# A change to a kernel

A Trainium2 kernel in Tile. Each change is traced through the code before it is run; then its result is given, and at the end why.

## The inputs

From the reference program:

~~~python
D_MODEL = 2048
BATCH = 1
SEQ = 256
DEPTH = 1
HGRN_WIDTH = D_MODEL // 2
HGRN_HEAD_DIM = 128
HGRN_HEADS = HGRN_WIDTH // HGRN_HEAD_DIM
CHUNK = 64
ATTN_WIDTH = D_MODEL - HGRN_WIDTH
ATTN_HEAD_DIM = 128
ATTN_HEADS = ATTN_WIDTH // ATTN_HEAD_DIM
ATTN_KV_HEADS = 2
KV_WIDTH = ATTN_KV_HEADS * ATTN_HEAD_DIM
WINDOW = 128
ATTN_BLOCK = 128
KEY_SPAN = ATTN_BLOCK + 2 * WINDOW
REL_BUCKETS = 32
REL_MAX_DIST = 128
D_FF = 5632
EPS = 1e-6
NEG_INF = -1e30
IN_SPLITS = (HGRN_WIDTH, HGRN_WIDTH, HGRN_WIDTH, HGRN_WIDTH, HGRN_WIDTH, ATTN_WIDTH, KV_WIDTH, KV_WIDTH)
IN_COLS = sum(IN_SPLITS)
kernel_name = "hymba_hgrn2_swa_macaron_sandwich"
_drawn_inputs = setup_inputs
def setup_inputs(seed: int = 0) -> dict:
    key = jax.random.key(seed)
    ks = jax.random.split(key, 20)
    f32 = jnp.float32
    def w(k, shape, fan_in):
        return jax.random.normal(k, shape, f32) * fan_in ** -0.5
    def gain(k, shape):
        return 1.0 + 0.02 * jax.random.normal(k, shape, f32)
    return {
        "x": jax.random.normal(ks[0], (BATCH, SEQ, D_MODEL), f32),
        "pre_norm_ffn1": gain(ks[1], (DEPTH, D_MODEL)),
        "post_norm_ffn1": gain(ks[2], (DEPTH, D_MODEL)),
        "w_ffn1_gate_up": w(ks[3], (DEPTH, D_MODEL, 2 * D_FF), D_MODEL),
        "w_ffn1_down": w(ks[4], (DEPTH, D_FF, D_MODEL), D_FF),
        "pre_norm_mix": gain(ks[5], (DEPTH, D_MODEL)),
        "post_norm_mix": gain(ks[6], (DEPTH, D_MODEL)),
        "w_mix_in": w(ks[7], (DEPTH, D_MODEL, IN_COLS), D_MODEL),
        "hgrn_lower_bounds_fwd": 0.1 * jax.random.normal(ks[8], (DEPTH + 1, HGRN_WIDTH), f32),
        "hgrn_lower_bounds_bwd": 0.1 * jax.random.normal(ks[9], (DEPTH + 1, HGRN_WIDTH), f32),
        "hgrn_out_norm": gain(ks[10], (DEPTH, HGRN_WIDTH)),
        "attn_sink": 0.5 * jax.random.normal(ks[11], (DEPTH, ATTN_HEADS), f32),
        "w_mix_out": w(ks[12], (DEPTH, HGRN_WIDTH + ATTN_WIDTH, D_MODEL), HGRN_WIDTH + ATTN_WIDTH),
        "pre_norm_ffn2": gain(ks[13], (DEPTH, D_MODEL)),
        "post_norm_ffn2": gain(ks[14], (DEPTH, D_MODEL)),
        "w_ffn2_gate_up": w(ks[15], (DEPTH, D_MODEL, 2 * D_FF), D_MODEL),
        "w_ffn2_down": w(ks[16], (DEPTH, D_FF, D_MODEL), D_FF),
        "rel_bias_table": 0.5 * jax.random.normal(ks[17], (REL_BUCKETS, ATTN_HEADS), f32),
    }
def setup_inputs(seed=0):
    import zlib
    import numpy as np
    out = dict(_drawn_inputs(seed))
    spreads = {}
    factors = {'post_norm_ffn1': 3.557,
     'post_norm_mix': 3.98,
     'hgrn_out_norm': 11.974,
     'attn_sink': 86.2,
     'pre_norm_ffn2': 17.918,
     'post_norm_ffn2': 96.523,
     'rel_bias_table': 2.712}
    for name, (base, spread) in spreads.items():
        noise = np.random.default_rng([zlib.crc32(name.encode()), seed]).standard_normal(out[name].shape)
        drawn = base * np.exp(spread * noise) if base else spread * noise
        out[name] = __import__('jax').numpy.asarray(drawn.astype(out[name].dtype))
    for name, factor in factors.items():
        out[name] = (out[name] * factor).astype(out[name].dtype)
    return out
~~~

## The kernel

This version passes the check below. Parts that the changes do not touch are left out, as marked.

~~~python
import math
from contextlib import ExitStack
import numpy as np
import concourse.bass as bass
import concourse.tile as tile
from concourse import mybir
from concourse.masks import make_identity
from concourse._compat import with_exitstack
F32 = mybir.dt.float32
F32R = mybir.dt.float32r
U8 = mybir.dt.uint8
I32 = mybir.dt.int32
BF16 = mybir.dt.bfloat16
AF = mybir.ActivationFunctionType
ALU = mybir.AluOpType
AX = mybir.AxisListType
P = 128
D = 2048
T = 256
DFF = 5632
KT = D // P
EPS = 1e-6
NEG = -1e30
CHUNK = 64
HEADS = 8
HD = 128
WINDOW = 128
REL_BUCKETS = 32
REL_MAX_DIST = 128
REL_W = 512
@with_exitstack
def hymba_layer_kernel(
    ctx: ExitStack,
    tc: tile.TileContext,
    x: bass.AP,
# ... lines 36 to 54 left out
    trimask: bass.AP,
    out: bass.AP,
):
    nc = tc.nc
    const = ctx.enter_context(tc.tile_pool(name="const", bufs=1))
    xp = ctx.enter_context(tc.tile_pool(name="xp", bufs=1))
    rawp = ctx.enter_context(tc.tile_pool(name="rawp", bufs=3))
    hip = ctx.enter_context(tc.tile_pool(name="hip", bufs=5))
    lop = ctx.enter_context(tc.tile_pool(name="lop", bufs=5))
    psum = ctx.enter_context(tc.tile_pool(name="psum", bufs=4, space=bass.MemoryType.PSUM))
    dram = ctx.enter_context(tc.tile_pool(name="dram", bufs=1, space=bass.MemoryType.DRAM))
    uid = [0]
    def nm(s):
        uid[0] += 1
        return f"{s}_{uid[0]}"
    def pa():
        return psum.tile([P, 512], F32, tag="pa", name=nm("pa"))
    def pb():
        return psum.tile([P, 512], F32, tag="pb", name=nm("pb"))
    def new_X():
        return xp.tile([P, 2, D], F32, tag="X", name=nm("X"))
    res = {"X": new_X()}
    def load_x(m, q, n=1):
        sl = slice(q * 512, (q + n) * 512)
        nc.sync.dma_start(res["X"][:, m, sl], x[0, m * P : (m + 1) * P, sl])
    warm = const.tile([P, 4], F32, tag="warm", name="warm")
    nc.vector.memset(warm, 0.0)
    nc.scalar.activation(warm, warm, AF.Silu)
    ident = const.tile([P, P], F32, tag="ident", name="ident")
    make_identity(nc, ident)
    ones = const.tile([P, P], F32, tag="ones", name="ones")
    nc.vector.memset(ones, 1.0)
    mhalf = const.tile([P, 4], F32, tag="mhalf", name="mhalf")
    nc.vector.memset(mhalf, -0.5)
    stat = ctx.enter_context(tc.tile_pool(name="stat", bufs=4))
    stat.tile([P, 104], F32, tag="line", name="line", bufs=1)
    def to_columns(srcs, tag, eng):
        rows = const.tile([P, P], F32, tag="rows", name=nm("rows"))
        r0 = 0
        for src in srcs:
            n = src.shape[0] // P
            eng.dma_start(rows[r0 : r0 + n, :], src.rearrange("(j p) -> j p", p=P))
            r0 += n
        cols = const.tile([P, r0], F32, tag=tag, name=tag)
        ps = pb()
        nc.tensor.transpose(ps[:, :r0], rows[:r0, :], ident[:r0, :r0])
        nc.vector.tensor_copy(cols, ps[:, :r0])
        return cols
    idle = stat.tile([P, 512], BF16, tag="jk", name="idle", bufs=1)
    nc.vector.memset(idle, 0.0)
    def busy(n):
        bank = pb()
        for i in range(n):
            nc.tensor.matmul(bank, idle[:, 0:P], idle, start=(i == 0), stop=(i == n - 1))
    busy(5)
    gain1 = to_columns([pre_norm_ffn1[0]], "gain1", nc.sync)
    load_x(0, 0)
    busy(2)
    R = const.tile([P, T], F32, tag="R", name="R")
    scales = const.tile([P, 8], F32, tag="scales", name="scales")
    rs2, two, rest = (scales[:, 2 * i : 2 * i + 2] for i in range(3))
    def load(src, between=None):
        raw = rawp.tile([P, 2048], F32, tag="raw", name=nm("raw"))
        if len(src.shape) == 4:
            dst = raw.rearrange("p (a n b) -> p a n b", a=src.shape[1], n=src.shape[2])
            parts = [(dst[:, a], src[:, a]) for a in range(src.shape[1])]
        else:
            parts = [(raw.rearrange("p (a b) -> p a b", a=src.shape[1]), src)]
        for i, (to, of) in enumerate(parts):
            if i and between:
                between()
            nc.sync.dma_start(to, of)
        return raw
    def split_load(src, hp=hip, lp=lop, between=None, middle=None):
        return split(load(src, between), hp, lp, middle)
    def split(raw, hp=hip, lp=lop, middle=None):
        hs, ls = [], []
        for i in range(2):
            if i and middle:
                middle()
            h, l = split_half(raw, i, hp, lp)
            hs.append(h)
            ls.append(l)
        return hs, ls
    def split_half(raw, i, hp=hip, lp=lop):
        part = raw[:, i * 1024 : (i + 1) * 1024]
        h = hp.tile([P, 1024], F32R, tag="h", name=nm("h"))
        l = lp.tile([P, 1024], F32R, tag="l", name=nm("l"))
        split_act(h, l, part)
        return h, l
    def split_act(hi, lo, src):
        nc.scalar.copy(hi, src)
        nc.vector.tensor_tensor(lo, src, hi.bitcast(F32), ALU.subtract)
    def rsqrt_of(ssq, scale, eps):
        tot = stat.tile([P, 1], F32, tag="tot", name=nm("tot"))
        nc.vector.tensor_reduce(tot, ssq, axis=AX.X, op=ALU.add)
        v = stat.tile([P, 1], F32, tag="v", name=nm("v"))
        nc.vector.tensor_scalar(v, tot, scale, eps, ALU.mult, ALU.add)
        r = stat.tile([P, 1], F32, tag="r", name=nm("r"))
        nc.gpsimd.tensor_tensor(r, v, mhalf[:, 0:1], ALU.pow)
        return r
    far = {}
    shim = ctx.enter_context(tc.tile_pool(name="shim", bufs=1, side="right"))
    shim.tile([P, 104], F32, tag="shim", name="shim")
    def open_far(bufs):
        far["cm"] = tc.tile_pool(name=nm("far"), bufs=bufs, side="right", reuse_waits="tile")
        far["pool"] = far["cm"].__enter__()
    def close_far():
        far["cm"].__exit__(None, None, None)
    def new_xt():
        open_far(2)
        return [far["pool"].tile([P, 8, 2, T], F32R, tag="xt", name=nm("xt")) for _ in range(2)]
    def turn(m, q):
        bank = pa() if m == 0 else pb()
        for j in range(4):
            k = q * 4 + j
            nc.tensor.transpose(
                bank[:, j * P : (j + 1) * P], res["X"][:, m, k * P : (k + 1) * P], ident
            )
        return bank
    last = {}
    def take_views(m, q, gain, xt, bank, js=range(4)):
        for j in js:
            k = q * 4 + j
            src = bank[:, j * P : (j + 1) * P]
            hi, lo = (xt[k // 8][:, k % 8, i, m * P : (m + 1) * P] for i in range(2))
            yield src, gain[:, k : k + 1], hi, lo
    def take_hi(*a):
        for src, g, hi, lo in take_views(*a):
            last["act"] = nc.scalar.mul(hi, src, g)
    def take_lo(*a):
        for src, g, hi, lo in take_views(*a):
            nc.vector.scalar_tensor_tensor(
                lo, src, g, hi.bitcast(F32), ALU.mult, ALU.subtract
            )
    def take(*a):
        take_hi(*a)
        take_lo(*a)
    def pre_stats():
        with tc.issue_after(last["act"].ins):
            pre_stats_now()
    def pre_stats_now():
        for m in range(2):
            ssq = stat.tile([P, 4], F32, tag="ssq", name=nm("ssq"))
            for q in range(4):
                jk = stat.tile([P, 512], BF16, tag="jk", name=nm("jk"), bufs=1)
                nc.scalar.activation(
                    jk, res["X"][:, m, q * 512 : (q + 1) * 512], AF.Square, accum_out=ssq[:, q : q + 1]
                )
            r = rsqrt_of(ssq, 1.0 / D, EPS)
            last["rs2"] = nc.vector.tensor_copy(rs2[:, m : m + 1], r)
    def power_and_rest():
        for part, a, b in ((two, 0x7F800000, 0), (rest, 0x007FFFFF, 0x3F800000)):
            nc.vector.tensor_scalar(
                part.bitcast(I32), rs2.bitcast(I32), a, b, ALU.bitwise_and, ALU.bitwise_or
            )
    def spread(factor=rs2):
        ps = pb()
        for m in range(2):
            dg = stat.tile([P, P], F32, tag="dg", name=nm("dg"), bufs=2)
            nc.vector.tensor_scalar(dg, ident, factor[:, m : m + 1], None, ALU.mult)
            nc.tensor.matmul(ps[:, m * P : (m + 1) * P], ones, dg, start=True, stop=True)
        nc.vector.tensor_copy(R, ps[:, :T])
    def xcol(xt, k, part=None):
        t = xt[k // 8][:, k % 8]
        if part is None:
            return t.rearrange("p a t -> p (a t)")
        return t[:, part, :]
    def chunk_T(w, c0, kh, **kw):
        return split_load(
            w[kh * 1024 : (kh + 1) * 1024, c0 : c0 + 256].rearrange("(k p) c -> p k c", p=P),
            **kw,
        )
    def proj_T(*a, **kw):
        for _ in proj_T_pieces(*a, **kw):
            pass
    def proj_T_pieces(w, c0, xt, slot, khs=(0, 1), parts=None):
        for i, kh in enumerate(khs):
            hs, ls = parts[i] if parts else chunk_T(w, c0, kh)
            def weights(t, kk, f):
                o = (kk % 4) * 256 + f * P
                return t[kk // 4][:, o : o + P]
            def big(kk, f):
                k = kh * 8 + kk
                nc.tensor.matmul(
                    slot[f], weights(hs, kk, f), xcol(xt, k), start=(k == 0), stop=(k == KT - 1)
                )
            def small(kk, f):
                nc.tensor.matmul(
                    slot[f][:, 0:T],
                    weights(ls, kk, f),
                    xcol(xt, kh * 8 + kk, 0),
                    start=False,
                    stop=False,
                )
            pairs = [(kk, f) for kk in range(8) for f in range(2)]
            held = 2 if kh == 1 else 0
            steps = [(big, at) for at in pairs[: 16 - held]]
            steps += [(small, at) for at in pairs]
            steps += [(big, at) for at in pairs[16 - held :]]
            for n, (products, at) in enumerate(steps):
                products(*at)
                if n % 4 == 3:
                    yield
    class LeadN:
        def __init__(self, w, c0, slot):
            self.w, self.c0, self.slot = w, c0, slot
        def load(self):
            raws = [load(source_N(self.w, self.c0, 512, kc)) for kc in range(2)]
            self.parts = [split(raws[0]), ([], [])]
            self.late = raws[1]
        def more(self, i):
            for part, of in zip(self.parts[1], split_half(self.late, i)):
                part.append(of)
        def pieces(self, m, xt):
            for k in range(8):
                hs, ls = self.parts[k // 4]
                products_N(xt, self.slot, m, k, hs[k % 4 // 2], ls[k % 4 // 2], k % 2 * 512, 512)
                if k % 2:
                    yield
    def source_N(w, c0, n, kc):
        kn = 2048 // n
        return w[kc * kn * P : (kc + 1) * kn * P, c0 : c0 + n].rearrange("(k p) c -> p k c", p=P)
    def products_N(xt, slot, m, k, h, l, o, n):
        xh = xcol(xt, k, 0)[:, m * P : (m + 1) * P]
        xl = xcol(xt, k, 1)[:, m * P : (m + 1) * P]
        dst = slot[m][:, 0:n]
        nc.tensor.matmul(dst, xh, h[:, o : o + n], start=(k == 0), stop=False)
        nc.tensor.matmul(dst, xh, l[:, o : o + n], start=False, stop=False)
        nc.tensor.matmul(dst, xl, h[:, o : o + n], start=False, stop=(k == KT - 1))
    def proj_N(w, c0, n, xt, slot, k0=0):
        kn = 2048 // n
        half = kn // 2
        for kc in range(k0 // kn, KT // kn):
            hs, ls = split_load(source_N(w, c0, n, kc))
            for m in range(2):
                for kk in range(kn):
                    i = kk // half
                    products_N(xt, slot, m, kc * kn + kk, hs[i], ls[i], kk % half * n, n)
    S3, S1, S2, S4 = range(4)
    def sums_of(u, w):
        nc.vector.tensor_tensor(
            w[:, 0:2, :], u[:, 0, :].rearrange("p (m t) -> p m t", m=2), u[:, :, P:T], ALU.subtract
        )
        nc.vector.tensor_tensor(w[:, S2, :], w[:, S1, :], u[:, 0, 0:P], ALU.subtract)
        nc.vector.tensor_tensor(w[:, S4, :], u[:, 1, 0:P], w[:, S2, :], ALU.add)
        return w
    class Blocks:
        AHEAD = False
        ahead = None
        def __init__(self, tiles, sums):
            self.tiles, self.sums = tiles, sums
        def begin(self, order, c=None):
            self.order, self.pos, self.seen = order, 0, {}
            self.c = c or [[pa(), pa()], [pb(), pb()]]
            self.p = None
            at = [i for i, u in enumerate(order) if u in self.sums]
            some = len(at)
            plain = len(order) - some
            self.after = at[-1] + 1 if at else len(order) - 1
            self.rest = 6 * (len(order) - self.after - 1)
            self.of = {}
            for i in range(4):
                self.of["p", i] = 3 * some
                self.of["c", i // 2, i % 2] = 6 * plain + (3 * some if i < 3 else 0)
        def bank(self, at):
            return self.p[at[1]] if at[0] == "p" else self.c[at[1]][at[2]]
        def three(self, at, ah, al, h, l):
# ... lines 323 to 334 left out
        def plain(self, u, hs, ls, m, n, k):
            a = self.tiles[u]
            ms = slice(m * P, (m + 1) * P)
            cs = slice(n * 512, (n + 1) * 512)
            self.three(("c", m, n), a[:, k, 0, ms], a[:, k, 1, ms], hs[k][:, cs], ls[k][:, cs])
        def one_block(self):
            return (
                p.tile([P, 1024], F32R, tag=t, name=nm(t))[:, 0:512]
                for p, t in ((hip, "h"), (lop, "l"))
            )
        def seven(self, u, aside=None):
            self.left_early(u)
            raw = load(self.source(u))
            if aside:
                aside()
            b11, b12, b21, b22 = (raw[:, i * 512 : (i + 1) * 512] for i in range(4))
            four = raw.rearrange("p (i c) -> p i c", i=4)
            h, l = self.one_block()
            split_act(h, l, b11)
            nc.vector.tensor_tensor(
                four[:, 0:2], four[:, 0::3], four[:, 1:2].to_broadcast([P, 2, 512]), ALU.add
            )
            lower = split_half(raw, 1)
            nc.vector.tensor_tensor(b22, b11, b22, ALU.add)
            upper = split_half(raw, 0)
            nc.vector.tensor_tensor(b21, b22, b21, ALU.add)
            if aside:
                aside()
            last = split_half(raw, 1)
            if not self.p:
                self.p = [pa(), pa(), pb(), pb()]
            a, w = self.tiles[u], self.left_sums(u)
            def lhs(k, m):
                return [a[:, k, i, m * P : (m + 1) * P] for i in range(2)]
            def summed(j):
                return [w[:, j, i, :] for i in range(2)]
            def rhs(two, n):
                return [x[:, n * 512 : (n + 1) * 512] for x in two]
# ... lines 373 to 382 left out
        def left_early(self, u):
            pass
# ... lines 385 to 398 left out
        def begin_next(self):
            if len(self.ahead) == 1:
                self.ahead.append(load(self.source(self.ahead[0])))
            else:
                self.ahead += split_half(self.ahead[1], 0)
        def work(self, upto):
            while self.pos < upto:
                u = self.order[self.pos]
                if u in self.sums:
                    v = self.order[self.pos + 1]
                    if self.AHEAD and v not in self.sums and self.pos + 1 < upto:
                        self.ahead = [v]
                        self.seven(u, self.begin_next)
                    else:
                        self.seven(u)
                else:
                    if self.ahead:
                        _, raw, h, l = self.ahead
                        self.ahead = None
                        hs, ls = zip((h, l), split_half(raw, 1))
                    else:
                        hs, ls = split_load(self.source(u))
                    if self.pos == self.after + 1:
# ... lines 422 to 428 left out
    class Pairs(Blocks):
        HELD = 2
        AHEAD = True
        def __init__(self, w, orders, tiles, sums, room, gain_src, stored=False):
            super().__init__(tiles, sums)
            self.stored, self.left = stored, {}
            self.w, self.orders = w, orders
            self.room, self.post, self.gain_src = room, None, gain_src
            self.ssq = [
                stat.tile([P, 4], F32, tag="ssqr", name=nm("ssqr"), bufs=2) for _ in range(2)
            ]
            self.y = {}
            open_far(2)
            self.run(0)
        def run(self, now):
            self.now = now
            self.begin(self.orders[now])
        def source(self, u):
            src = self.w[u * 2 * P : (u + 1) * 2 * P, self.now * 1024 : (self.now + 1) * 1024]
            return src.rearrange("(k p) c -> p k c", p=P)
        def left_sums(self, u):
            if u in self.left:
                return self.left.pop(u)
            w = far["pool"].tile(
                [P, 4, 2, P], F32R, tag="sp", name=nm("sp"), bufs=4 if self.stored else 2
            )
            if self.stored:
                nc.sync.dma_start(w.bitcast(F32), self.sums[u])
            else:
                split_act(w[:, :, 0, :], w[:, :, 1, :], self.sums[u])
            return w
        def left_early(self, u):
            if self.stored:
                self.left[u] = self.left_sums(u)
        def one_block(self):
            return (
                far["pool"].tile([P, 512], F32R, tag=t, name=nm(t)) for t in ("ha", "la")
            )
        def half_gain(self, pool):
            pg = pool.tile([P, 1024], F32, tag="pg", name=nm("pg"), bufs=1)
            cs = slice(self.now * 1024, (self.now + 1) * 1024)
            nc.sync.dma_start(pg, self.gain_src[0:1, cs].broadcast_to([P, 1024]))
            self.pg = pg
        def folded(self):
            if self.now == 0:
                wide = self.room.tile([P, 2, 512], F32, tag="sp", name=nm("y"), bufs=2)
                y = [
                    [
                        self.room.tile([P, 512], F32, tag="z", name=nm("y")),
                        self.room.tile([P, 512], F32, tag="s", name=nm("y")),
                    ],
                    [wide[:, i, :] for i in range(2)],
                ]
            else:
                t = self.post.tile([P, 2, 2, 512], F32, tag="tmp", name=nm("y"), bufs=1)
                y = [[t[:, m, n, :] for n in range(2)] for m in range(2)]
            for m in range(2):
                for n in range(2):
                    self.y[m, 2 * self.now + n] = y[m][n]
            return y
        def squares(self, m, n):
            jk = stat.tile([P, 512], BF16, tag="jk", name=nm("jk"), bufs=1)
            q = 2 * self.now + n
            nc.scalar.activation(
                jk, self.c[m][n], AF.Square, accum_out=self.ssq[m][:, q : q + 1]
            )
        def gains(self, m, n, dst=None):
            if dst is None:
                dst = self.y[m, 2 * self.now + n]
            nc.vector.tensor_tensor(
                dst, self.c[m][n], self.pg[:, n * 512 : (n + 1) * 512], ALU.mult
            )
        def first_run(self):
            self.work(len(self.orders[0]))
            for m in range(2):
                for n in range(2):
                    self.squares(m, n)
                    self.gains(m, n)
            self.run(1)
        def finish(self, mul, post, new_x=None, gain=None, lead=None):
            order = self.orders[1]
            n_order = len(order)
            self.post = post
            self.work(n_order - self.HELD)
            held = []
            for u in order[n_order - self.HELD :]:
                held.append((u, *split_load(self.source(u), hp=post, lp=post)))
            close_far()
            self.half_gain(post)
            if new_x:
                new_x()
            X = res["X"]
            if lead:
                lead.load()
            r = [None, None]
            y = self.y
            def products(m, n, part):
                for u, k, hs, ls in [
                    (u, k, hs, ls) for u, hs, ls in held for k in range(2)
                ][part]:
                    self.plain(u, hs, ls, m, n, k)
            def squares(m, n):
                self.squares(m, n)
                if n == 1:
                    r[m] = rsqrt_of(self.ssq[m], 1.0 / (D * mul * mul), EPS / (mul * mul))
            gains = self.gains
            def update(m, q):
                sl = slice(q * 512, (q + 1) * 512)
                nc.vector.scalar_tensor_tensor(
                    X[:, m, sl], y[m, q], r[m], X[:, m, sl], ALU.mult, ALU.add
                )
            def update_aside(m, q):
                sl = slice(q * 512, (q + 1) * 512)
                nc.scalar.mul(y[m, q], y[m, q], r[m])
                nc.gpsimd.tensor_tensor(X[:, m, sl], X[:, m, sl], y[m, q], ALU.add)
            ordered = {mybir.EngineType.PE, mybir.EngineType.DVE, mybir.EngineType.Activation}
            every = slice(None)
            if gain is None:
                def store(m, q):
                    sl = slice(q * 512, (q + 1) * 512)
                    nc.sync.dma_start(out[0, m * P : (m + 1) * P, sl], X[:, m, sl])
                def in_place(n):
                    gains(1, n, dst=self.c[1][n])
                    y[1, 2 + n] = self.c[1][n]
                with tc.manual_schedule(engines=ordered):
# ... lines 554 to 576 left out
            banks = {}
            def turned(m, q):
                banks[m, q] = turn(m, q)
            def hi(m, q):
                take_hi(m, q, gain, xt, banks[m, q])
            def lo(m, q):
                take_lo(m, q, gain, xt, banks[m, q])
            with tc.manual_schedule(engines=ordered):
# ... lines 585 to 597 left out
                def took(m, q):
                    hi(m, q)
                    lo(m, q)
                turned(0, 0)
                took(0, 0)
                products(1, 1, slice(3, None))
                turned(0, 1)
                squares(1, 1)
                took(0, 1)
# ... lines 607 to 611 left out
                next(first)
                turned(1, 0)
                took(1, 0)
                gains(1, 1)
                next(first)
                turned(1, 1)
                took(1, 1)
                for _ in first:
                    pass
                for m, q in ((0, 2), (1, 2), (0, 3), (1, 3)):
                    update(m, q)
                    next(second)
                    turned(m, q)
                    took(m, q)
                for _ in second:
                    pass
            return xt
    def post_pool():
        return tc.tile_pool(name=nm("post"), bufs=4, reuse_waits="tile")
    def halves_sum(z, banks):
        for f in range(2):
            nc.scalar.copy(z[:, f, :], banks[f][:, T : 2 * T])
            nc.vector.tensor_tensor(z[:, f, :], banks[f][:, 0:T], z[:, f, :], ALU.add)
    def bcR():
        return R[:, None, :].to_broadcast([P, 2, T])
    NG = DFF // 512
    NU = DFF // 256
    LATE = 8
    MIXED_IN = (1, 3, 5)
    MIXED = (*range(0, 18, 2), 20, 21)
    def pair_of(xt, u):
        return xt[u // 4][:, u % 4 * 2 : u % 4 * 2 + 2]
    class Gated(Blocks):
        def __init__(self, w, c):
            super().__init__({}, {})
            self.w = w.rearrange("(k p) (n c) -> p k n c", p=P, n=2)
            self.group(0, c)
        def group(self, g, c=None):
            self.g = g
            self.begin(range(KT // 2), c)
        def source(self, u):
            return self.w[:, 2 * u : 2 * u + 2, :, self.g * 512 : (self.g + 1) * 512]
        def left_sums(self, u):
            return self.sums[u]
        def see(self, xt):
            for u in range(KT // 2):
                self.tiles[u] = pair_of(xt, u)
        def load(self):
            raws = [load(self.source(u)) for u in range(2)]
            self.parts = [split(raws[0]), ([], [])]
            self.late = raws[1]
        def more(self, i):
            for part, of in zip(self.parts[1], split_half(self.late, i)):
                part.append(of)
        def piece(self, u, k, m):
            for n in range(2):
                self.plain(u, *self.parts[u], m, n, k)
        def pieces(self, m, xt):
            self.see(xt)
            for u in range(2):
                for k in range(2):
                    self.piece(u, k, m)
                    yield
            self.pos = 2
    def ffn(gated, w_dn, post_gain, again, gain=None, lead=None, aside=None):
        with ExitStack() as st:
            work = st.enter_context(tc.tile_pool(name=nm("wk"), bufs=1, reuse_waits="tile"))
            late = st.enter_context(tc.tile_pool(name=nm("hl"), bufs=LATE, reuse_waits="tile"))
            early_cm = tc.tile_pool(name=nm("he"), bufs=NU - LATE, reuse_waits="tile")
            early = early_cm.__enter__()
            hts, sums = [], {}
            rooms = []
            def room_for(tag):
                return work.tile([P, 512], F32, tag=tag, name=nm(tag))
            def where_X_was(i):
                if not rooms:
                    t = xp.tile([P, 4, 1024], F32R, tag="X", name=nm("rooms"))
                    rooms.extend(t[:, i] for i in range(4))
                return rooms[i]
            def even(u):
                x = gated.tiles[u].rearrange("p k i t -> p (k i) t")
                nc.vector.tensor_tensor(
                    x, x.bitcast(F32), R[:, None, :].to_broadcast([P, 4, T]), ALU.mult
                )
                if u in MIXED_IN:
                    x = gated.tiles[u].bitcast(F32)
                    whole = room_for("z").rearrange("p (k t) -> p k t", k=2)
                    nc.vector.tensor_tensor(whole, x[:, :, 0, :], x[:, :, 1, :], ALU.add)
                    ws = sums_of(whole, room_for("s").rearrange("p (j t) -> p j t", j=4))
                    if MIXED_IN.index(u) == 2:
                        w = where_X_was(1).rearrange("p (j i t) -> p j i t", j=4, i=2)
                    else:
                        w = work.tile([P, 4, 2, P], F32R, tag="sp", name=nm("xs"), bufs=2)
                    split_act(w[:, :, 0, :], w[:, :, 1, :], ws)
                    gated.sums[u] = w
            def folded():
                a, b = room_for("z"), room_for("s")
                return [[a, b], [a, b]]
            gated.folded = folded
            def units(c, scale):
                zs = []
                for m in range(2):
                    z = room_for("zs"[m])
                    nc.scalar.activation(z, c[m][0], AF.Silu, scale=scale[:, m : m + 1])
                    nc.vector.scalar_tensor_tensor(
                        z, c[m][1], scale[:, m : m + 1], z, ALU.mult, ALU.mult
                    )
                    zs.append(z)
                yield
                for j in range(2):
                    bank = (pa, pb)[j]()
                    for i in range(2):
                        for m in range(2):
                            o = i * T + m * P
                            k = 2 * j + i
                            nc.tensor.transpose(
                                bank[:, o : o + P], zs[m][:, k * P : (k + 1) * P], ident
                            )
                    g = len(hts)
                    u = bank.rearrange("p (k t) -> p k t", k=2)
                    if g in MIXED:
                        u = room_for("z").rearrange("p (k t) -> p k t", k=2)
                        nc.scalar.copy(u.rearrange("p k t -> p (k t)"), bank)
                    pool = early if g < NU - LATE else late
                    ht = pool.tile([P, 2, 2, T], F32R, tag="ht", name=nm("ht"))
                    split_act(ht[:, :, 0, :], ht[:, :, 1, :], u)
                    hts.append(ht)
                    if g in MIXED:
                        ws = sums_of(u, room_for("s").rearrange("p (j t) -> p j t", j=4))
                        w = where_X_was(0).rearrange("p (j i t) -> p j i t", j=4, i=2)
                        split_act(w[:, :, 0, :], w[:, :, 1, :], ws)
                        sums[g] = dram.tile([P, 4, 2, P], F32, tag=f"ss{g}", name=nm("ss"))
                        nc.gpsimd.dma_start(sums[g], w.bitcast(F32))
                yield
            pre_stats()
            waiting = None
            for g in range(NG):
                if g:
                    gated.group(g)
                for u in range(gated.pos, KT // 2):
                    gated.work(u + 1)
                    if g == 0:
                        if u == 4:
                            power_and_rest()
                            spread(two)
                        for done in {4: (0, 1, 2), 5: (3, 4), 6: (5, 6), 7: (7,)}.get(u, ()):
                            even(done)
                        if u == 5 and aside:
                            aside()
                    if waiting and u == 0:
                        next(waiting)
                waiting = units(gated.c, rest if g else rs2)
                next(waiting)
            close_far()
            orders = [
                [1, 3, 0, 5, 2, 4, 7, 6, 8, 9, 10, 11, 12, 13, 14, 15, 16, 20, 17, 21, 18, 19],
                [1, 0, 2, 3, 4, 5, 6, 14, 7, 8, 9, 10, 16, 11, 12, 13, 20, 21, 15, 17, 18, 19],
            ]
            sums.update((u, None) for u in MIXED if u not in sums)
            rows = Pairs(w_dn, orders, hts, sums, work, post_gain, stored=True)
            rows.half_gain(far["pool"])
            rows.work(1)
            next(waiting)
            rows.first_run()
            rows.work(NU - 4)
            early_cm.__exit__(None, None, None)
            post = st.enter_context(post_pool())
            return rows.finish(
                mul=0.5, post=post, new_x=again, gain=gain and gain(), lead=lead
            )
    def two_banks():
        return [[pa(), pa()], [pb(), pb()]]
    gated = Gated(w_ffn1_gate_up[0], two_banks())
    xt = new_xt()
    gated.see(xt)
    with tc.manual_schedule():
        banks = {}
        def turned(*at):
            banks[at] = turn(*at)
        def taken(m, q, js=range(4)):
            take(m, q, gain1, xt, banks[m, q], js)
        raw = rawp.tile([P, 2048], F32, tag="raw", name=nm("raw"))
        first = gated.source(0)
        def arrive(i):
            nc.sync.dma_start(raw[:, i * 512 : (i + 1) * 512], first[:, i // 2, i % 2])
        h, l = (
            p.tile([P, 1024], F32R, tag=t, name=nm(t)) for p, t in ((hip, "h"), (lop, "l"))
        )
        def half(i):
            cs = slice(i * 512, (i + 1) * 512)
            split_act(h[:, cs], l[:, cs], raw[:, cs])
        def piece(m, n):
            gated.plain(0, [h], [l], m, n, 0)
# ... lines 805 to 810 left out
        load_x(1, 1)
        raws = [load(gated.source(1))]
        load_x(0, 2, 2)
        load_x(1, 2, 2)
        raws.append(load(gated.source(2)))
        turned(0, 0)
        taken(0, 0, [0])
        busy(3)
        half(0)
        taken(0, 0, [1, 2, 3])
        turned(1, 0)
        piece(0, 0)
        taken(1, 0, [0])
# ... lines 824 to 826 left out
        piece(1, 1)
        hs, ls = zip((h, l), split_half(raw, 1))
        gated.parts = {0: (hs, ls)}
        taken(1, 0, [1, 2, 3])
        gated.piece(0, 1, 0)
        gated.piece(0, 1, 1)
        gated.parts[1] = split(raws[0])
        turned(0, 1)
        turned(1, 1)
        taken(0, 1)
        taken(1, 1)
        for k in range(2):
            for m in range(2):
                gated.piece(1, k, m)
        gated.parts[2] = split(raws[1])
        for k in range(2):
            for m in range(2):
                gated.piece(2, k, m)
                turned(m, 2 + k)
        for q in (2, 3):
            for m in range(2):
                taken(m, q)
        gated.pos = 3
    later = {}
    def spread_bias():
        tab = stat.tile([REL_BUCKETS, HEADS], F32, tag="tab", name="tab", bufs=1)
        nc.gpsimd.dma_start(tab, rel_bias_table)
        rows = rawp.tile([P, 2048], F32, tag="raw", name="bias_rows")
        oh = rows[0:REL_BUCKETS, 0:REL_W]
        ng = rows[0:HEADS, REL_W : 2 * REL_W]
        vec = rows[0:HEADS, 2 * REL_W : 3 * REL_W]
        nc.gpsimd.dma_start(oh, onehot)
        nc.gpsimd.dma_start(ng, negwin)
        bps = pb()
        nc.tensor.matmul(bps[0:HEADS, :], tab, oh, start=True, stop=True)
        nc.vector.tensor_tensor(vec, bps[0:HEADS, :], ng, ALU.add)
        row = dram.tile([HEADS, REL_W], F32, tag="row", name="row")
        nc.gpsimd.dma_start(row, vec)
        later["flat"] = row.rearrange("a r -> (a r)")
    def other_vectors():
        spread_bias()
        later["cols"] = to_columns(
# ... lines 869 to 877 left out
            "cols",
            nc.gpsimd,
        )
    def again_from(src):
        def again():
            res["X"] = new_X()
            for m in range(2):
                nc.sync.dma_start(res["X"][:, m, :], src[m * P : (m + 1) * P, :])
        return again
    vbanks = [pa(), pa()]
    xt = ffn(
        gated,
# ... lines 890 to 898 left out
    with ExitStack() as s2:
        keepy = s2.enter_context(tc.tile_pool(name="keepy", bufs=1, reuse_waits="tile"))
        mid_cm = tc.tile_pool(name="mid", bufs=1, reuse_waits="tile")
        mid = mid_cm.__enter__()
        scanm = mid.tile([P, 512], BF16, tag="scanm", name="scanm")
        nc.gpsimd.memset(scanm, 1.0)
        sv = scanm.rearrange("p (n c) -> p n c", c=P)
        nc.gpsimd.memset(sv[:, :, 0:1], 0.0)
        trif = mid.tile([P, 512], F32, tag="q", name="trif")
        nc.sync.dma_start(trif, trimask)
        tri = mid.tile([P, 512], U8, tag="tri", name="tri")
        nc.gpsimd.tensor_copy(tri, trif)
        sink = mid.tile([P, HEADS], F32, tag="sink", name="sink")
        nc.sync.dma_start(sink, attn_sink[0:1, :].broadcast_to([P, HEADS]))
        lbm = mid.tile([P, 16], F32, tag="lbm", name="lbm")
        e0 = mid.tile([P, 16], F32, tag="e0", name="e0")
        e1 = mid.tile([P, 16], F32, tag="e1", name="e1")
        lb = mid.tile([P, 16], F32, tag="lb", name="lb")
        oml = mid.tile([P, 16], F32, tag="oml", name="oml")
        def lower_bounds():
            l0, l1 = cols[:, 32:48], cols[:, 48:64]
            nc.vector.tensor_tensor(lbm, l0, l1, ALU.max)
            nc.vector.tensor_tensor(e0, l0, lbm, ALU.subtract)
            nc.vector.tensor_tensor(e1, l1, lbm, ALU.subtract)
            nc.scalar.activation(e0, e0, AF.Exp)
            nc.scalar.activation(e1, e1, AF.Exp)
            nc.vector.tensor_tensor(e1, e0, e1, ALU.add)
            nc.vector.reciprocal(e1, e1)
            nc.vector.tensor_tensor(lb, e0, e1, ALU.mult)
            nc.vector.tensor_scalar(oml, lb, -1.0, 1.0, ALU.mult, ALU.add)
        w_in = w_mix_in[0]
        vh = mid.tile([P, 2, 1024], F32, tag="vh", name="vh")
        for cg in range(2):
            sl = [pa(), pa()] if cg else vbanks
            if cg == 0:
                pre_stats()
                with tc.issue_after(last["rs2"].ins):
                    lower_bounds()
            proj_N(w_in, 1024 + cg * 512, 512, xt, sl, k0=0 if cg else 8)
            for m in range(2):
                nc.scalar.mul(
# ... lines 940 to 942 left out
        def side_step(pieces=1):
            wait[0] -= pieces
            while side and wait[0] <= 0:
                n = next(side[0], None)
                if n is None:
                    side.pop(0)
                else:
                    wait[0] = n
        def side_finish(gen):
            while gen in side:
                side_step(100)
        def headpair(c0, tag, bufs=1, aside=None, backwards=False):
            sl = [pa(), pa()]
            for i, _ in enumerate(proj_T_pieces(w_in, c0, xt, sl)):
                if i == 8 and aside:
                    aside()
                side_step()
            z = mid.tile([P, 2, T], F32, tag=tag, name=nm(tag), bufs=bufs)
            halves_sum(z, sl)
            if backwards:
                y = mid.tile([P, 2, T], F32, tag="ot", name=nm(tag), bufs=2)
# ... lines 964 to 974 left out
        va = mid.tile([P, 2, 256], F32, tag="va", name="va")
        sl = [pa(), pa()]
        proj_N(w_in, 6400, 256, xt, sl)
        for m in range(2):
            nc.scalar.mul(va[:, m, :], sl[m][:, :256], rs2[:, m : m + 1])
        keep = [mid.tile([P, 2, 2, P], F32, tag=f"keep{j}", name=f"keep{j}") for j in range(2)]
        for t in keep:
            nc.gpsimd.memset(t, 0.0)
        yt = [None] * 8
        ysums = {}
        LAG_AT, LAG_NORM, LAG_SOFTMAX, LAG_LAST, LAG_PT = 3, 7, 22, 14, 4
        def hgrn_dir(hp, z, q, d):
# ... lines 987 to 991 left out
            k = mid.tile([P, 2, T], F32, tag="k", name=nm("k"))
# ... lines 993 to 995 left out
            cum = mid.tile([P, 512], F32, tag=f"cum{d}", name=nm("cum"))
# ... lines 997 to 1004 left out
            dm = mid.tile([P, 512], F32, tag="dm", name=nm("dm"))
# ... lines 1006 to 1009 left out
            qd = mid.tile([P, 512], F32, tag=f"qd{d}", name=nm("qd"))
            nc.scalar.activation(qd, dm, AF.Exp)
            kd = mid.tile([P, 512], F32, tag=f"kd{d}", name=nm("kd"))
# ... lines 1013 to 1017 left out
            kx = mid.tile([P, 2, P], F32, tag=f"kx{d}", name=nm("kx"))
            qx = mid.tile([P, 2, P], F32, tag=f"qx{d}", name=nm("qx"))
# ... lines 1020 to 1031 left out
        def hgrn_heads(hp, fw, bw, ot):
            ats = []
            for j in range(2):
# ... lines 1035 to 1050 left out
                at = mid.tile([P, 4, P], F32, tag="at", name=nm("at"), bufs=2)
# ... lines 1052 to 1070 left out
            on = mid.tile([P, 2, 2, P], F32, tag="on", name=nm("on"))
            nc.scalar.activation(on, o4, AF.Square)
            ssq = stat.tile([P, 4], F32, tag="ssq", name=nm("ssqo"))
# ... lines 1074 to 1077 left out
            rr = stat.tile([P, 4], F32, tag="rr", name=nm("rr"))
# ... lines 1079 to 1090 left out
        def gated(hp, ot, gen):
            g = headpair(4096 + hp * 256, "g")
            side_finish(gen)
            sg = mid.tile([P, 2, T], F32, tag="on", name=nm("sg"))
# ... lines 1095 to 1101 left out
            t = keepy.tile([P, 2, 2, T], F32R, tag=f"yt{hp}", name=nm("yh"))
# ... lines 1103 to 1105 left out
        def windows(flat, off):
            return bass.AP(flat.tensor, flat.offset + off, [[1, P], [1, T]])
        def attention(hp, q):
            kv = hp // 2
            sc = mid.tile([P, 4, T], F32, tag="sc", name=nm("sc"))
            for j in range(2):
                h = hp * 2 + j
                bias = mid.tile([P, 2, T], F32, tag="bias", name=nm("bias"))
# ... lines 1114 to 1134 left out
            mx = stat.tile([P, 4], F32, tag="mx", name=nm("mx"))
            nc.vector.tensor_reduce(mx, sc, axis=AX.X, op=ALU.max)
            es = stat.tile([P, 4], F32, tag="es", name=nm("es"))
# ... lines 1138 to 1154 left out
            sm = stat.tile([P, 4], F32, tag="sm", name=nm("sm"))
# ... lines 1156 to 1165 left out
            pt = mid.tile([P, 2, 2, T], F32, tag="sc", name=nm("pt"))
# ... lines 1167 to 1189 left out
            t = keepy.tile([P, 2, 2, T], F32R, tag=f"yt{4 + hp}", name=nm("ya"))
            a = av.rearrange("p (j t) -> p j t", j=2)
            if hp < 2:
                a = mid.tile([P, 2, T], F32, tag="bias", name=nm("av"))
                nc.scalar.copy(a.rearrange("p j t -> p (j t)"), av)
                room = keepy.tile([P, 4, P], F32, tag=f"sy{hp}", name=nm("sy"))
# ... lines 1196 to 1200 left out
        for hp in range(4):
# ... lines 1202 to 1213 left out
            ot = mid.tile([P, 2, T], F32, tag="ot", name=nm("ot"), bufs=2)
# ... lines 1215 to 1224 left out
        yroom = s2.enter_context(tc.tile_pool(name="yroom", bufs=1, reuse_waits="tile"))
        orders = [[0, 1, 4, 6, 5, 7, 2, 3], [0, 4, 1, 5, 6, 7, 2, 3]]
        rows = Pairs(w_mix_out[0], orders, yt, ysums, yroom, post_norm_mix)
# ... lines 1228 to 1231 left out
        rows.finish(mul=1.0, post=post, gain=gain2, lead=gated)
    kept = dram.tile([T, D], F32, tag="kept", name="kept")
# ... lines 1234 to 1236 left out
def _rel_buckets(rel):
    nb = REL_BUCKETS // 2
    max_exact = nb // 2
    bucket = (rel > 0).astype(np.int32) * nb
    n = np.abs(rel)
    large = max_exact + (
        np.log(np.maximum(n, 1) / max_exact) / np.log(REL_MAX_DIST / max_exact) * (nb - max_exact)
    ).astype(np.int32)
    large = np.minimum(large, nb - 1)
    return bucket + np.where(n < max_exact, n, large).astype(np.int32)
def _shape_constants():
    rel = np.arange(REL_W) - 255
    inside = np.abs(rel) <= WINDOW
    onehot = np.zeros((REL_BUCKETS, REL_W), np.float32)
    onehot[_rel_buckets(rel)[inside], np.arange(REL_W)[inside]] = 1.0
    negwin = np.broadcast_to(np.where(inside, 0.0, NEG).astype(np.float32), (HEADS, REL_W))
    s = np.arange(P)[:, None]
    c = np.arange(P)[None, :]
    fwd = s <= c
    bwd = s >= c
    tri = np.stack([fwd, bwd, fwd, bwd], axis=1).reshape(P, 4 * P).astype(np.float32)
    return {"onehot": onehot, "negwin": np.ascontiguousarray(negwin), "trimask": tri}
_INS = [
# ... lines 1260 to 1278 left out
_OUTS = [((1, T, D), "float32")]
def kernel(**inputs):
# ... lines 1281 to 1289 left out
    for name, a in data.items():
        arrays[f"in_{name}_dram"] = a
        args.append(nc.dram_tensor(f"in_{name}_dram", a.shape, _mybir.dt.from_np(a.dtype), kind="ExternalInput").ap())
    for i, (shape, dtype) in enumerate(_OUTS):
        dt = _mybir.dt.from_np(_np.dtype(dtype))
        args.append(nc.dram_tensor(f"out_{i}_dram", shape, dt, kind="ExternalOutput").ap())
# ... lines 1296 to 1301 left out
~~~

## The check

Each version is built for the chip and then run in the instruction-level simulator with its race detector on. The run must end, and the outputs must be finite and agree with the reference within bounds. A version can fail by a data race, a semaphore race, a deadlock, NaN or inf, wrong values, a read of memory that it has not written, or a refusal by the build. The simulator fills memory that was never written with NaN and refuses most reads of bytes that still belong to an earlier tile. Tile gives a tile its slot at its first write; tiles of one tag take their slots in the order in which the code first writes them, while other ready work may be reordered; a deadlock over slots is found when the kernel is built.

## Change 1, to the kernel above

~~~diff
--- before.py
+++ after.py
@@ -58,7 +58,7 @@
     nc = tc.nc
     const = ctx.enter_context(tc.tile_pool(name="const", bufs=1))
     xp = ctx.enter_context(tc.tile_pool(name="xp", bufs=1))
-    rawp = ctx.enter_context(tc.tile_pool(name="rawp", bufs=3))
+    rawp = ctx.enter_context(tc.tile_pool(name="rawp", bufs=1))
     hip = ctx.enter_context(tc.tile_pool(name="hip", bufs=5))
     lop = ctx.enter_context(tc.tile_pool(name="lop", bufs=5))
     psum = ctx.enter_context(tc.tile_pool(name="psum", bufs=4, space=bass.MemoryType.PSUM))
@@ -113,13 +113,19 @@
     R = const.tile([P, T], F32, tag="R", name="R")
     scales = const.tile([P, 8], F32, tag="scales", name="scales")
     rs2, two, rest = (scales[:, 2 * i : 2 * i + 2] for i in range(3))
+    raws = [rawp.tile([P, 2048], F32, tag=f"raw{i}", name=f"raw{i}") for i in range(3)]
+    def new_raw():
+        raws.append(raws.pop(0))
+        return raws[-1]
     def load(src, between=None):
-        raw = rawp.tile([P, 2048], F32, tag="raw", name=nm("raw"))
+        raw = new_raw()
         if len(src.shape) == 4:
             dst = raw.rearrange("p (a n b) -> p a n b", a=src.shape[1], n=src.shape[2])
             parts = [(dst[:, a], src[:, a]) for a in range(src.shape[1])]
         else:
-            parts = [(raw.rearrange("p (a b) -> p a b", a=src.shape[1]), src)]
+            n = src.shape[1]
+            dst = raw.rearrange("p (a b) -> p a b", a=n)
+            parts = [(dst[:, a : a + n // 2], src[:, a : a + n // 2]) for a in (0, n // 2)]
         for i, (to, of) in enumerate(parts):
             if i and between:
                 between()
@@ -471,14 +477,11 @@
             self.pg = pg
         def folded(self):
             if self.now == 0:
-                wide = self.room.tile([P, 2, 512], F32, tag="sp", name=nm("y"), bufs=2)
-                y = [
-                    [
-                        self.room.tile([P, 512], F32, tag="z", name=nm("y")),
-                        self.room.tile([P, 512], F32, tag="s", name=nm("y")),
-                    ],
-                    [wide[:, i, :] for i in range(2)],
+                wide = [
+                    self.room.tile([P, 2, 512], F32, tag="sp", name=nm("y"), bufs=3)
+                    for _ in range(2)
                 ]
+                y = [[t[:, i, :] for i in range(2)] for t in wide]
             else:
                 t = self.post.tile([P, 2, 2, 512], F32, tag="tmp", name=nm("y"), bufs=1)
                 y = [[t[:, m, n, :] for n in range(2)] for m in range(2)]
@@ -516,6 +519,7 @@
             close_far()
             self.half_gain(post)
             if new_x:
+                raws.pop()
                 new_x()
             X = res["X"]
             if lead:
@@ -648,7 +652,7 @@
             self.group(0, c)
         def group(self, g, c=None):
             self.g = g
-            self.begin(range(KT // 2), c)
+            self.begin([0, 2, 1, 4, 3, 5, 6, 7] if g == 1 else range(KT // 2), c)
         def source(self, u):
             return self.w[:, 2 * u : 2 * u + 2, :, self.g * 512 : (self.g + 1) * 512]
         def left_sums(self, u):
@@ -682,11 +686,12 @@
             hts, sums = [], {}
             rooms = []
             def room_for(tag):
-                return work.tile([P, 512], F32, tag=tag, name=nm(tag))
+                o = "zs".index(tag) * 512
+                return where_X_was(1)[:, o : o + 512]
             def where_X_was(i):
                 if not rooms:
-                    t = xp.tile([P, 4, 1024], F32R, tag="X", name=nm("rooms"))
-                    rooms.extend(t[:, i] for i in range(4))
+                    t = xp.tile([P, 4, 1024], F32, tag="X", name=nm("rooms"))
+                    rooms.extend([t[:, 0], t[:, 1], t[:, 2:4].rearrange("p a b -> p (a b)")])
                 return rooms[i]
             def even(u):
                 x = gated.tiles[u].rearrange("p k i t -> p (k i) t")
@@ -698,10 +703,7 @@
                     whole = room_for("z").rearrange("p (k t) -> p k t", k=2)
                     nc.vector.tensor_tensor(whole, x[:, :, 0, :], x[:, :, 1, :], ALU.add)
                     ws = sums_of(whole, room_for("s").rearrange("p (j t) -> p j t", j=4))
-                    if MIXED_IN.index(u) == 2:
-                        w = where_X_was(1).rearrange("p (j i t) -> p j i t", j=4, i=2)
-                    else:
-                        w = work.tile([P, 4, 2, P], F32R, tag="sp", name=nm("xs"), bufs=2)
+                    w = work.tile([P, 4, 2, P], F32R, tag="sp", name=nm("xs"), bufs=3)
                     split_act(w[:, :, 0, :], w[:, :, 1, :], ws)
                     gated.sums[u] = w
             def folded():
@@ -718,8 +720,8 @@
                     )
                     zs.append(z)
                 yield
-                for j in range(2):
-                    bank = (pa, pb)[j]()
+                turned = [pa(), pb()]
+                for j, bank in enumerate(turned):
                     for i in range(2):
                         for m in range(2):
                             o = i * T + m * P
@@ -727,6 +729,7 @@
                             nc.tensor.transpose(
                                 bank[:, o : o + P], zs[m][:, k * P : (k + 1) * P], ident
                             )
+                for bank in turned:
                     g = len(hts)
                     u = bank.rearrange("p (k t) -> p k t", k=2)
                     if g in MIXED:
@@ -739,9 +742,9 @@
                     if g in MIXED:
                         ws = sums_of(u, room_for("s").rearrange("p (j t) -> p j t", j=4))
                         w = where_X_was(0).rearrange("p (j i t) -> p j i t", j=4, i=2)
-                        split_act(w[:, :, 0, :], w[:, :, 1, :], ws)
+                        split_act(w[:, :, 0, :].bitcast(F32R), w[:, :, 1, :].bitcast(F32R), ws)
                         sums[g] = dram.tile([P, 4, 2, P], F32, tag=f"ss{g}", name=nm("ss"))
-                        nc.gpsimd.dma_start(sums[g], w.bitcast(F32))
+                        nc.gpsimd.dma_start(sums[g], w)
                 yield
             pre_stats()
             waiting = None
@@ -758,13 +761,15 @@
                             even(done)
                         if u == 5 and aside:
                             aside()
+                        if u == 6:
+                            raws.append(where_X_was(2))
                     if waiting and u == 0:
                         next(waiting)
                 waiting = units(gated.c, rest if g else rs2)
                 next(waiting)
             close_far()
             orders = [
-                [1, 3, 0, 5, 2, 4, 7, 6, 8, 9, 10, 11, 12, 13, 14, 15, 16, 20, 17, 21, 18, 19],
+                [1, 3, 0, 5, 2, 7, 4, 9, 6, 11, 8, 10, 13, 12, 15, 14, 16, 17, 20, 21, 18, 19],
                 [1, 0, 2, 3, 4, 5, 6, 14, 7, 8, 9, 10, 16, 11, 12, 13, 20, 21, 15, 17, 18, 19],
             ]
             sums.update((u, None) for u in MIXED if u not in sums)
@@ -790,7 +795,7 @@
             banks[at] = turn(*at)
         def taken(m, q, js=range(4)):
             take(m, q, gain1, xt, banks[m, q], js)
-        raw = rawp.tile([P, 2048], F32, tag="raw", name=nm("raw"))
+        raw = new_raw()
         first = gated.source(0)
         def arrive(i):
             nc.sync.dma_start(raw[:, i * 512 : (i + 1) * 512], first[:, i // 2, i % 2])
@@ -851,7 +856,7 @@
     def spread_bias():
         tab = stat.tile([REL_BUCKETS, HEADS], F32, tag="tab", name="tab", bufs=1)
         nc.gpsimd.dma_start(tab, rel_bias_table)
-        rows = rawp.tile([P, 2048], F32, tag="raw", name="bias_rows")
+        rows = new_raw()
         oh = rows[0:REL_BUCKETS, 0:REL_W]
         ng = rows[0:HEADS, REL_W : 2 * REL_W]
         vec = rows[0:HEADS, 2 * REL_W : 3 * REL_W]
~~~

### Trace

1. Hunks in order.
 - `rawp` goes from `bufs=3` to `bufs=1`.
 - Three permanent tiles `raw0..raw2` sit in a list `raws`. `new_raw()` rotates that list, `load` takes its buffer from it, and 3-D sources are fetched in two DMAs.
 - `Pairs.folded` uses two `sp` tiles with `bufs=3` in place of `z`, `s` and one `sp`.
 - `finish` calls `raws.pop()` before `new_x()`.
 - Gated group 1 gets a new unit order.
 - `room_for` and `where_X_was` put `z` and `s` in the rooms tile of tag `X`, now F32. Room 2 is its upper 8 KiB.
 - `even` always takes `sp` with `bufs=3`.
 - `units` does all its transposes first, with one `pa` and one `pb` bank. The split casts by `bitcast`.
 - `raws.append(where_X_was(2))` runs at g=0, u=6.
 - The first `orders` list is permuted.
 - The first `raw` and the bias rows use `new_raw()`.

2. Space. `raw` was 3 x 8 KiB and is still 3 x 8 KiB. `work` loses `z` and `s` (2 + 2 KiB) and gains one 4 KiB `sp`, for a net of zero. `yroom` held 2+2+8 KiB and now holds 12 KiB. Nothing grows.

3. The split DMA. For `source_N` with n=512, `src.shape[1]` is 4, giving halves (0:2) and (2:4). For the Pairs source the shape is 2, giving (0:1) and (1:2). With n=256 it is 8, giving 4 and 4. Every byte of the tile is covered.

4. Rounding and operands. `where_X_was(0)` and `(1)` are F32 tiles. `split_act(w[...].bitcast(F32R), ...)` writes through F32R and reads `hi.bitcast(F32)`. The DMA source `w` is F32 into the F32 `sums[g]`, so there is no cast. The operands are legal.

5. PSUM in `units`. Two banks, one from `pa` and one from `pb`, are both written before either is evacuated. Each tag has four slots, and group g's four `c` banks take two of each, so room remains for one more of each. The copies that free them do not wait on later transposes.

6. Permuted orders. Group 1's list [0,2,1,4,3,5,6,7] holds each of 0..7 once. The first down order also holds 0..21 once each: 1,3,0,5,2,7,4,9,6,11,8,10,13,12,15,14,16,17,20,21,18,19. The last two, 18 and 19, stay plain.

7. Name scope. Which `raws` does `new_raw` see? It closes over the local of `hymba_layer_kernel`. Later, in the same function body (a `with` opens no scope), stands `raws = [load(gated.source(1))]`.
 - Start: [r0, r1, r2].
 - `raw = new_raw()` gives r0, leaving [r1, r2, r0].
 - `load(gated.source(1))` returns r1, then the name is rebound to [r1].
 - `raws.append(load(gated.source(2)))`: the pop and append return r1 again, and the list becomes [r1, r1].
 Unit 2's weights thus overwrite unit 1's in r1. The two DMAs are ordered by tracked dependencies, so there is no race. `gated.parts[1] = split(raws[0])` comes after both in the code and so reads unit 2's weights. Units 1 and 2 would then both multiply by `source(2)`. This yields finite wrong values if the kernel runs. The lists inside `LeadN.load` and `Gated.load` are method locals and harmless.

8. The appended room. At g=0, u=6 the list [r1, r1] becomes [r1, r1, X], where X is part of the rooms tile of tag `X` (pool `xp`, `bufs=1`). Which entry does `raws.pop()` in `finish` remove? It takes the last one, that is, the one most recently handed out. X is last only if the number of loads between append and pop is a multiple of the list length.

9. Counting loads in the first `ffn`. After the append, g=0 has u=7, one load. Groups 1..10 have 8 each, 80. Each down unit loads once, through `seven`, through `begin_next` for the unit ahead, or through `split_load`: 22 in run 0 and 22 in run 1, the held two included, since they are split before `close_far()`. The total is 1 + 80 + 44 = 125. The bias rows come at u=5, before the append. Lines of `work` and `seven` are left out; the printed ones account for one load per unit.

10. With length 3, 125 leaves 2. [r1, r1, X] after one turn is [r1, X, r1], and after two is [X, r1, r1]. `raws.pop()` removes r1 and leaves [X, r1]. With length 4, had the rebinding not happened, 125 leaves 1 and X would be third of four, so X would stay there too. The dead room remains in the rotation either way.

11. What follows. `new_x()` creates a new tile of tag `X` and starts its DMAs, but the single slot belongs to the rooms tile until that tile's release, which depends on all of its accessors. `lead.load()` then calls `load`, whose first buffer is X: a write to rooms after the new tile's first write in the code. Could the scheduler move that load ahead? For this load alone, possibly. But the list is [X, r1], so every second load of the mixer also goes into rooms: `proj_N` and `proj_T_pieces` all call `load`.

12. Does the release then depend on the new X? Those loads reuse the buffer only after their earlier contents are split into `h`/`l` tiles, of which five slots exist per tag. These are freed by matmuls of the mixer, which read `xt`. `xt` comes from `turned` and `took` in `finish`, which transpose `res["X"]` after `update`. So the new X waits for the release of rooms, that waits for mixer loads, those wait for mixer matmuls, and those wait for the new X. No reordering opens this cycle, and five `h` slots cannot hold the whole mixer's weights.

13. The call arguments of the first `ffn` are left out, yet `new_x=again` with `again_from` defined beside it, and `k0=... 8` with `vbanks`, indicate that both a reload and a lead are passed. Without the lead, the mixer's own `load` calls still meet the stale room.

14. Forecast. Two faults appear. The rebound `raws` makes unit 1's weights wrong, but shows only when a run is compared. The mistaken `raws.pop()` leaves the old X tile in use after its successor needs the slot, a cycle over slots that is found while the kernel is built, so it should be met first. Wrong values are the second candidate, should a left-out line change the load count.

Verdict before the run: it deadlocks (chance of passing: 3 in 100).

### Result

The version deadlocked.

~~~text
DeadlockException: Deadlock detected!
Tile X_975_5794 (needed by I-5795, InstDMACopy from kernel.py::890) is waiting for a slot of tag 'X' of pool 'xp' (bufs=1); all of that tag's slots are held by rooms_66_473.
If the tiles on a line above must be live at the same time, raise bufs= for their tag or give some of them another tag.
  line 1301, in kernel: with _tile.TileContext(nc) as tc:
~~~

## Trying a fix

Steps 8 to 12 found this: `raws.pop()` misses the room, so `rooms_66_473` keeps the only slot of `X` that `X_975_5794`, written by I-5795, awaits. Step 7's rebinding is the second slip. Removal must go by identity, since ring position depends on the load count.

~~~diff
--- before.py
+++ after.py
@@ -520,5 +520,5 @@
             self.half_gain(post)
             if new_x:
-                raws.pop()
+                raws[:] = [r for r in raws if r is not res["room"]]
                 new_x()
             X = res["X"]
@@ -763,5 +763,6 @@
                             aside()
                         if u == 6:
-                            raws.append(where_X_was(2))
+                            res["room"] = where_X_was(2)
+                            raws.append(res["room"])
                     if waiting and u == 0:
                         next(waiting)
@@ -815,8 +816,8 @@
         load_x(0, 1)
         load_x(1, 1)
-        raws = [load(gated.source(1))]
+        fetched = [load(gated.source(1))]
         load_x(0, 2, 2)
         load_x(1, 2, 2)
-        raws.append(load(gated.source(2)))
+        fetched.append(load(gated.source(2)))
         turned(0, 0)
         taken(0, 0, [0])
@@ -836,5 +837,5 @@
         gated.piece(0, 1, 0)
         gated.piece(0, 1, 1)
-        gated.parts[1] = split(raws[0])
+        gated.parts[1] = split(fetched[0])
         turned(0, 1)
         turned(1, 1)
@@ -844,5 +845,5 @@
             for m in range(2):
                 gated.piece(1, k, m)
-        gated.parts[2] = split(raws[1])
+        gated.parts[2] = split(fetched[1])
         for k in range(2):
             for m in range(2):
~~~

With the room removed by identity, no load after `new_x()` reaches the old tile, whatever the count. Separate names keep `raw0` to `raw2` in the ring and give units 1 and 2 their own weights. Space is unchanged. The remaining risk is a left-out line that uses `raws`, or a slot or ordering fault later in the kernel that the deadlock hid; both seem less likely than a pass. Chance of passing: 84 in 100.

The patched version passed the check.

The run confirms that the two edits together pass the simulated check; the patched version was not run on a chip. It does not prove the rename alone, nor the load count, which no longer matters. The patch cures the fault for the check: it adds no wait and gives up no part of the change. The one printed `finish` call with a reload stands in `ffn` and goes through the mended lines, so the printed code shows no other place to mend.

## Why change 1 failed

A single-slot tile may be followed by a new tile of its tag only when each access to the old one can finish without the new one. This is Tile's release rule: the release depends on all accessors. A borrowed view must therefore leave the ring before the first load into it that waits, or whose loaded bytes are read by work that waits, directly or through other work, for the new tile.

Before the change `load` took a fresh `raw` tile each time and `raws` was only a short list of loaded buffers, so binding that name did no harm and no load could reach the rooms tile. The closing path through the mixer is likely, since the message names only the waiting tile and the holder.

On a chip. The build stops while the instructions are being ordered, so no program exists and nothing reaches a chip.

The trace in hindsight. The forecast was right. Steps 8 to 10 decided it: the count of 125 loads, recounted, leaves the room in the list with three entries or with four. Step 9 rested on left-out lines of `work` and `seven`, step 13 on the left-out call arguments, and step 12 on partly left-out lines of `finish` for the closing path. The result settles that the reload is part of the program being built and that the rooms tile was not released. The second fault, in step 7, where unit 1 reads unit 2's weights, was never seen as wrong values, because the build of the failing version stopped first. The patched version does not have it: the loaded buffers are now in `fetched`, and `raws` stays the ring.

To carry over. When a rotating buffer list borrows part of another tile, count the rotations between the append and the pop to see which entry leaves, or remove the entry by identity. Also search the whole function for a later binding of the list's name.
